# A change to a kernel

A Trainium2 kernel in Tile. Each change is traced through the code before it is run; then its result is given, and at the end why.

## The inputs

From the reference program:

~~~python
D_MODEL = 1024
BATCH = 1
SEQ = 512
DEPTH = 2
N_MEM = 256
HEAD_DIM = 64
MAIN_W = 3 * D_MODEL // 4
N_HEADS = MAIN_W // HEAD_DIM
MEM_HEADS = 4
MEM_W = D_MODEL - MAIN_W
MEM_HEAD_DIM = MEM_W // MEM_HEADS
MIX_W = MAIN_W + MEM_W
NSA_KV_HEADS = 1
NSA_KV_W = NSA_KV_HEADS * HEAD_DIM
CMP_LEN = 32
CMP_STRIDE = 16
CMP_HIDDEN = 4 * HEAD_DIM
SLC_BLOCK = 64
SLC_TOPK = 16
WINDOW = 512
NSA_Q_CHUNK = 64
FORCE_SCORE = 1.0e4
MOBA_BLOCK = 256
MOBA_TOPK = 3
MOBA_Q_CHUNK = 8
REL_BUCKETS = 32
REL_MAX_DIST = 128
D_FF = 2816
CONV_W = 3
N_A = DEPTH // 2
N_B = DEPTH - N_A
ALPHA = (2.0 * DEPTH) ** 0.25
BETA = (8.0 * DEPTH) ** -0.25
LN_EPS = 1e-5
NEG_INF = -1e30
TINY = 1e-30
A_IN_SIZES = (MAIN_W, NSA_KV_W, NSA_KV_W, NSA_KV_W, NSA_KV_W, NSA_KV_W, NSA_KV_W, 3 * N_HEADS, MEM_W)
A_IN = sum(A_IN_SIZES)
B_IN_SIZES = (MAIN_W, MEM_W)
B_IN = sum(B_IN_SIZES)
kernel_name = 'yoco_nsa_moba_hybrid'
_drawn_inputs = setup_inputs
def setup_inputs(seed: int = 0) -> dict:
    key = jax.random.key(seed)
    keys = iter(jax.random.split(key, 32))
    def nrm(shape, scale):
        return jax.random.normal(next(keys), shape, jnp.float32) * scale
    L = CMP_LEN * HEAD_DIM
    return {
        'x': nrm((BATCH, SEQ, D_MODEL), 1.0),
        'mem': nrm((BATCH, N_MEM, D_MODEL), 1.0),
        'rel_bias': nrm((REL_BUCKETS, N_HEADS), 0.5),
        'a_w_in': nrm((N_A, D_MODEL, A_IN), D_MODEL ** -0.5),
        'a_cmp_pe_k': nrm((N_A, CMP_LEN, HEAD_DIM), 0.1),
        'a_cmp_w1_k': nrm((N_A, L, CMP_HIDDEN), L ** -0.5),
        'a_cmp_w2_k': nrm((N_A, CMP_HIDDEN, HEAD_DIM), CMP_HIDDEN ** -0.5),
        'a_cmp_pe_v': nrm((N_A, CMP_LEN, HEAD_DIM), 0.1),
        'a_cmp_w1_v': nrm((N_A, L, CMP_HIDDEN), L ** -0.5),
        'a_cmp_w2_v': nrm((N_A, CMP_HIDDEN, HEAD_DIM), CMP_HIDDEN ** -0.5),
        'a_w_mem_kv': nrm((N_A, D_MODEL, 2 * MEM_W), D_MODEL ** -0.5),
        'a_w_out': nrm((N_A, MIX_W, D_MODEL), BETA * MIX_W ** -0.5),
        'shared_w_kv': nrm((D_MODEL, 2 * MAIN_W), D_MODEL ** -0.5),
        'b_w_in': nrm((N_B, D_MODEL, B_IN), D_MODEL ** -0.5),
        'b_w_mem_kv': nrm((N_B, D_MODEL, 2 * MEM_W), D_MODEL ** -0.5),
        'b_w_out': nrm((N_B, MIX_W, D_MODEL), BETA * MIX_W ** -0.5),
        'ln1_g': 1.0 + nrm((DEPTH, D_MODEL), 0.02),
        'ln1_b': nrm((DEPTH, D_MODEL), 0.02),
        'ln2_g': 1.0 + nrm((DEPTH, D_MODEL), 0.02),
        'ln2_b': nrm((DEPTH, D_MODEL), 0.02),
        'ffn_w_in': nrm((DEPTH, D_MODEL, 2 * D_FF), D_MODEL ** -0.5),
        'ffn_conv_w': nrm((DEPTH, CONV_W, D_FF), CONV_W ** -0.5),
        'ffn_conv_b': nrm((DEPTH, D_FF), 0.02),
        'ffn_w_out': nrm((DEPTH, D_FF, D_MODEL), BETA * D_FF ** -0.5),
    }
def setup_inputs(seed=0):
    import zlib
    import numpy as np
    out = dict(_drawn_inputs(seed))
    spreads = {}
    factors = {'a_cmp_pe_k': 8.0,
     'a_cmp_w1_k': 3.391,
     'a_cmp_w2_k': 3.375,
     'a_cmp_pe_v': 5.397,
     'a_w_mem_kv': 2.944,
     'b_w_mem_kv': 2.916,
     'ffn_conv_b': 8.0}
    for name, (base, spread) in spreads.items():
        noise = np.random.default_rng([zlib.crc32(name.encode()), seed]).standard_normal(out[name].shape)
        drawn = base * np.exp(spread * noise) if base else spread * noise
        out[name] = jnp.asarray(drawn.astype(out[name].dtype))
    for name, factor in factors.items():
        out[name] = (out[name] * factor).astype(out[name].dtype)
    return out
~~~

## The kernel

This version passes the check below. Parts that the changes do not touch are left out, as marked.

~~~python
import math
from contextlib import ExitStack
import numpy as np
import concourse.bass as bass
import concourse.tile as tile
from concourse import mybir
from concourse.masks import make_identity
F = mybir.dt.float32
R = mybir.dt.float32r
I32 = mybir.dt.int32
AF = mybir.ActivationFunctionType
ALU = mybir.AluOpType
AX = mybir.AxisListType
D = 1024
S = 512
NT = 4
KC = 8
NH = 12
DH = 64
NMEM = 256
NMH = 4
# ... lines 22 to 28 left out
NREV = 640
NASC = 608
OFF = (0, 128, 384, 768)
def _bucket(n):
    n = np.maximum(n, 0)
    nf = np.maximum(n, 1).astype(np.float32)
    large = 16 + (np.log(nf / np.float32(16)) / np.float32(math.log(128 / 16))
                  * np.float32(16)).astype(np.int32)
    return np.where(n < 16, n, np.minimum(large, 31))
def _onehot():
    dist = np.concatenate([511 - np.arange(NREV), np.arange(NASC) - 127])
    oh = np.zeros((33, NREV + NASC), np.float32)
    row = np.where(dist >= 0, _bucket(dist), 32)
    oh[row, np.arange(NREV + NASC)] = 1.0
    return oh
SBUF = dict(raw=(2, 1024), hi=(4, 1024), lo=(4, 1024), nat=(4, 1024), xh=(1, 4096), xl=(1, 4096),
            o=(1, 4096), v=(2, 2560), pt=(6, 512), p=(4, 1312), kj=(4, 1024), kl=(2, 1024), qq=(5, 512),
            T=(2, 512), pc=(2, 512), ot=(1, 512))
# ... lines 47 to 53 stand in the diff
        self.one = ctx.enter_context(tc.tile_pool(name="one", bufs=1))
        self.st = ctx.enter_context(tc.tile_pool(name="st", bufs=16))
# ... lines 56 to 61 stand in the diff
    def ps(self, tag):
        self.n += 1
        return self.pp[tag].tile([128, 512], F, name=f"ps{tag}_{self.n}", tag=tag)
    def small(self, n, dt=F):
        self.n += 1
        if n <= 4:
            return self.s4.tile([128, 4], dt, name=f"s4_{self.n}", tag="s4")[:, 0:n]
        return self.st.tile([128, 16], dt, name=f"st_{self.n}", tag="st")[:, 0:n]
    def hi(self, dst, src):
        self.nc.scalar.activation(dst, src, AF.Copy)
    def lo(self, dst, src, hi):
        self.nc.vector.tensor_sub(dst, src, hi.bitcast(F))
    def mm(self, o, l, r, start, stop):
        self.nc.tensor.matmul(o, l, r, start=start, stop=stop)
    def mm3(self, o, lh, ll, rh, rl, start, stop):
        self.mm(o, lh, rh, start, False)
        self.mm(o, lh, rl, False, False)
        self.mm(o, ll, rh, False, stop)
    def tr(self, o, i):
        self.nc.tensor.transpose(o, i, self.ident)
    def unit(self, src, k):
        raw, h, l = self.al("raw"), self.al("hi", R), self.al("lo", R)
        v = lambda t: t.rearrange("p (k m) -> p k m", k=k)
        self.nc.sync.dma_start(v(raw), src)
        self.hi(h, raw)
        self.lo_eng.tensor_sub(l, raw, h.bitcast(F))
        return v(h), v(l)
    def cols(self, w, c):
        return self.unit(w[:, c:c + 128].rearrange("(k p) m -> p k m", p=128), 8)
    def rows(self, w, r):
        h, l = self.unit(w[r:r + 128, :].unsqueeze(1), 1)
        return h[:, 0, :], l[:, 0, :]
    def projT(self, ps, w, n0=0, n1=S):
        for k in range(KC):
# ... lines 96 to 101 stand in the diff
            for k in range(4):
                self.tr(ps[:, 128 * k:128 * k + 128], self.nat[tb][:, (4 * half + k) * 128:(4 * half + k) * 128 + 128])
            v = ps.rearrange("p (k t) -> p k t", k=4)
            sl = (slice(None), slice(4 * half, 4 * half + 4), slice(tb * 128, tb * 128 + 128))
            self.hi(self.xh[sl], v)
            self.lo(self.xl[sl], v, self.xh[sl])
    def new_xT(self):
        self.xh = self.al("xh", R).rearrange("p (k t) -> p k t", k=KC)
        self.xl = self.al("xl", R).rearrange("p (k t) -> p k t", k=KC)
    def setup(self):
        nc, a = self.nc, self.a
        self.nat = [self.al("nat") for _ in range(NT)]
        for tb in range(NT):
            nc.sync.dma_start(self.nat[tb], a["x"][0, tb * 128:tb * 128 + 128, :])
        self.ident = self.one.tile([128, 128], F, name="ident")
        make_identity(nc, self.ident)
        self.i2 = self.one.tile([64, 32], F, name="i2")
# ... lines 119 to 125 stand in the diff
    def tables(self):
        nc, a = self.nc, self.a
        oh = self.al("p")
        rb = self.one.tile([33, NH], F, name="rb")
# ... lines 130 to 145 stand in the diff
        ps = self.ps("mm")
        for jj in range(31):
            c = NREV + 16 * (24 - jj) + 96
# ... lines 149 to 159 stand in the diff
        o, e = 64 * half, 64 - 64 * half
        self.nc.scalar.activation(t[o:o + 64, :], ps[o:o + 64, :], AF.Copy, scale=SC)
        self.nc.vector.scalar_tensor_tensor(t[e:e + 64, :], ps[o:o + 64, :], SC, t[o:o + 64, :].bitcast(F),
                                            op0=ALU.mult, op1=ALU.subtract)
        return t
    def k2(self, hi, lo, src, o):
        e = 64 - o
        self.hi(hi[o:o + 64], src)
        self.hi(hi[e:e + 64], src)
        self.lo(lo[o:o + 64], src, hi[o:o + 64])
        self.lo(lo[e:e + 64], src, hi[o:o + 64])
    def k2tile(self, ps, half, tag):
        t = self.al(tag, R)
        hi, lo = t[:, 0:S], t[:, S:2 * S]
        self.k2(hi, lo, ps[64 * half:64 * half + 64, :], 64 * half)
        return hi, lo
    def weights(self, sm, gate, n):
        nc = self.nc
        r = self.small(n)
        nc.vector.tensor_scalar(r, sm, TINY, None, op0=ALU.max)
        nc.vector.reciprocal(r, r)
# ... lines 181 to 229 stand in the diff
        mh = t[:, 0:2048].rearrange("p (k t) -> p k t", k=KC)
        ml = t[:, 2048:4096].rearrange("p (k t) -> p k t", k=KC)
        for b in range(2):
            raw = self.al("raw")
            nc.sync.dma_start(raw, a["mem"][0, b * 128:b * 128 + 128, :])
            for half in range(2):
                ps = self.ps("PT")
                for k in range(4):
                    self.tr(ps[:, 128 * k:128 * k + 128], raw[:, (4 * half + k) * 128:(4 * half + k) * 128 + 128])
                v = ps.rearrange("p (k t) -> p k t", k=4)
                sl = (slice(None), slice(4 * half, 4 * half + 4), slice(b * 128, b * 128 + 128))
                self.hi(mh[sl], v)
                self.lo(ml[sl], v, mh[sl])
        K2 = []
        for pair in range(2):
            wk = self.cols(w, 128 * pair)
            ps = self.ps("mm")
            for k in range(KC):
                self.mm3(ps[:, 0:NMEM], wk[0][:, k, :], wk[1][:, k, :], mh[:, k, :], ml[:, k, :], k == 0, k == KC - 1)
            kt = self.al("kj", R)
            for half in range(2):
                hi, lo = kt[:, 512 * half:512 * half + 256], kt[:, 512 * half + 256:512 * half + 512]
                self.k2(hi, lo, ps[64 * half:64 * half + 64, 0:NMEM], 64 * half)
                K2.append((hi, lo))
        V2 = self.al("kj", R).rearrange("p (b h e) -> p b h e", b=2, h=NMH)
        wv = [self.unit(w[512 * j:512 * j + 512, 256:512].rearrange("(k p) m -> p k m", p=128), 4) for j in range(2)]
        ps = self.ps("mm")
        for b in range(2):
            for k in range(KC):
                sl = slice(128 * b, 128 * b + 128)
                self.mm3(ps[:, 256 * b:256 * b + 256], mh[:, k, sl], ml[:, k, sl],
                         wv[k // 4][0][:, k % 4, :], wv[k // 4][1][:, k % 4, :], k == 0, k == KC - 1)
        pv = ps.rearrange("p (b h e) -> p b h e", b=2, h=NMH)
        for b in range(2):
            self.hi(V2[:, b, :, 0:64], pv[:, b])
            self.lo(V2[:, b, :, 64:128], pv[:, b], V2[:, b, :, 0:64])
        return K2, V2
    def mem_head(self, q2, k2, v2, h):
        nc = self.nc
        P = self.al("p")
        nm, sm = self.small(4), self.small(4)
        for half in range(2):
            ps = self.ps("S")
# ... lines 273 to 277 left out
            for i in (2 * half, 2 * half + 1):
                nc.scalar.activation(P[:, 256 * i:256 * i + 256], ps[:, 256 * (i % 2):256 * (i % 2) + 256], AF.Exp,
                                     bias=nm[:, i:i + 1], scale=-1.0, accum_out=sm[:, i:i + 1])
        r = self.small(4)
        nc.vector.reciprocal(r, sm)
        for i in range(NT):
            L = P[:, 256 * i:256 * i + 256]
            nc.gpsimd.tensor_scalar(L, L, r[:, i:i + 1], 1.0, op0=ALU.mult, op1=ALU.mult)
        O = self.ps("O")
        for c in range(2):
            ps, ph, pl = self.ps("PT"), self.al("pt", R), self.al("pt", R)
# ... lines 289 to 295 left out
    def mem_attention(self, K2, V2, w, c):
        self.o = None
        for pair in range(2):
            ps = self.projT(self.ps("mm"), self.cols(w, c + 128 * pair))
            if self.o is None:
                self.o = self.al("o").rearrange("p (k t) -> p k t", k=KC)
            q = [self.q2(ps, half) for half in range(2)]
            for half in range(2):
                self.mem_head(q[half], K2[2 * pair + half], V2, 2 * pair + half)
    def compress(self, ps, row, pe, w1, w2, is_k):
        nc = self.nc
        t = self.al("p")
        t2, bt, hid, hT = t[:, 0:512], t[:, 512:1024].rearrange("p (c n) -> p c n", c=16), t[0:64, 1024:1280], t[:, 0:64]
# ... lines 309 to 311 left out
        for half in range(2):
# ... lines 313 to 319 left out
        ph = self.ps("PT")
# ... lines 321 to 327 left out
        pt = self.ps("PT")
# ... lines 329 to 331 left out
        po = self.ps("PT")
# ... lines 333 to 337 left out
        else:
# ... lines 339 to 342 left out
            for hh in range(4):
                sl = slice(32 * hh, 32 * hh + 32)
                self.hi(self.vcz[sl, hh, 0:64], po[sl, 0:64])
                self.lo(self.vcz[sl, hh, 64:128], po[sl, 0:64], self.vcz[sl, hh, 0:64])
    def compressed_group(self, g, q2):
        nc = self.nc
        Sb = [self.ps("S").rearrange("p (j n) -> p j n", n=64) for _ in range(2)]
        for qb in range(NT):
            for hh in range(4):
                self.mm(Sb[qb // 2][:, 4 * (qb % 2) + hh, :], q2[hh][:, 128 * qb:128 * qb + 128], self.kc2, True, True)
        L = self.al("p")[:, 0:512].rearrange("p (j n) -> p j n", n=32)
        for qb in range(NT):
            nc.vector.tensor_add(L[:, 4 * qb:4 * qb + 4, :], Sb[qb // 2][:, 4 * (qb % 2):4 * (qb % 2) + 4, 0:32],
                                 self.C[:, 4 * g:4 * g + 4, 24 - 8 * qb:56 - 8 * qb])
        for half in range(2):
            sl = slice(8 * half, 8 * half + 8)
            nc.vector.tensor_add(L[:, sl, :], L[:, sl, :], Sb[half][:, :, 32:64])
        mn, sm = self.small(16), self.small(16)
        nc.vector.tensor_reduce(mn, L, axis=AX.X, op=ALU.min)
        nc.vector.tensor_sub(L, L, mn.unsqueeze(2).to_broadcast([128, 16, 32]))
        nc.scalar.activation(L, L, AF.Exp, scale=-1.0)
        nc.vector.tensor_reduce(sm, L, axis=AX.X, op=ALU.add)
        r = self.small(16)
        nc.vector.tensor_scalar(r, sm, TINY, None, op0=ALU.max)
        nc.vector.reciprocal(r, r)
        nc.vector.tensor_mul(r.rearrange("p (t h) -> p t h", t=NT), r.rearrange("p (t h) -> p t h", t=NT),
                             self.G[:, :, 4 * g:4 * g + 4, 0])
        nc.gpsimd.tensor_mul(L, L, r.unsqueeze(2).to_broadcast([128, 16, 32]))
        ps, ph, pl = self.ps("PT"), self.al("pc", R), self.al("pc", R)
        Lf = L.rearrange("p j n -> p (j n)")
        for qb in range(NT):
            self.tr(ps[:, 128 * qb:128 * qb + 128], Lf[:, 128 * qb:128 * qb + 128])
        self.hi(ph, ps)
        self.lo(pl, ps, ph)
        return ph, pl
    def out_part(self, w, chunks, tb, first, last):
        nc = self.nc
        n = len(chunks)
        t = self.al("kj", R)[:, 0:256 * n].rearrange("p (s k t) -> p s k t", s=2, k=n)
        for k0 in range(0, n, 2):
            c = chunks[k0]
            src = self.o[:, c:c + 2, 128 * tb:128 * tb + 128]
            self.hi(t[:, 0, k0:k0 + 2, :], src)
            self.lo(t[:, 1, k0:k0 + 2, :], src, t[:, 0, k0:k0 + 2, :])
        for half in range(2):
            sl = slice(512 * half, 512 * half + 512)
            ps = self.ps("S" if last and tb % 2 else "mm")
            for k in range(n):
# ... lines 391 to 396 stand in the diff
        self.nc.sync.dma_start(bt, b[l:l + 1, :].to_broadcast([128, D]))
        return gt, bt
    def rstd(self, tb):
        nc = self.nc
        x = self.nat[tb]
        st, mv, y, t = self.small(12), self.small(2), self.small(1), self.small(1)
        for half in range(2):
# ... lines 404 to 406 left out
        nc.vector.tensor_scalar(v, v, EPS, None, op0=ALU.add)
        nc.vector.tensor_scalar(y.bitcast(I32), v.bitcast(I32), 1, None, op0=ALU.logical_shift_right)
        nc.vector.tensor_scalar(y.bitcast(I32), y.bitcast(I32), -1, 0x5F3759DF, op0=ALU.mult, op1=ALU.add)
        for _ in range(3):
            nc.vector.scalar_tensor_tensor(t, y, v, y, op0=ALU.mult, op1=ALU.mult)
            nc.vector.tensor_scalar(t, t, -0.5, 1.5, op0=ALU.mult, op1=ALU.add)
            nc.vector.tensor_mul(y, y, t)
        return mv[:, 0:1], y
    def norm_out(self, tb, gt, bt):
        nc = self.nc
        mu, y = self.rstd(tb)
        for half in range(2):
            c = slice(512 * half, 512 * half + 512)
            x = self.nat[tb][:, c]
# ... lines 421 to 447 stand in the diff
        win, wout = a["ffn_w_in"][l], a["ffn_w_out"][l]
        h = []
        t = self.al("o")
        h += [t[:, 512 * j:512 * j + 512] for j in range(8)]
        for _ in range(2):
            t = self.al("v")
            h += [t[:, 512 * j:512 * j + 512] for j in range(5)]
        h += [self.al("pt") for _ in range(4)]
        def gate(f, pa, pb):
            c = self.al("qq")
            w = self.cw[:, l, :]
            nc.scalar.activation(c, pa, AF.Identity, scale=w[:, 3 * f + 2:3 * f + 3], bias=self.cb[:, l, f:f + 1])
            nc.vector.scalar_tensor_tensor(c[:, 1:S], pa[:, 0:S - 1], w[:, 3 * f + 1:3 * f + 2], c[:, 1:S],
                                           op0=ALU.mult, op1=ALU.add)
            nc.vector.scalar_tensor_tensor(c[:, 2:S], pa[:, 0:S - 2], w[:, 3 * f:3 * f + 1], c[:, 2:S],
                                           op0=ALU.mult, op1=ALU.add)
            nc.scalar.activation(c, c, AF.Gelu_apprx_tanh)
            nc.vector.tensor_mul(h[f], c, pb)
        def wab(f):
            return self.cols(win, 128 * f), self.cols(win, DFF + 128 * f)
        w = [wab(f) for f in range(2)]
        p = [(self.ps("S"), self.ps("mm")) for f in range(2)]
        for half in range(2):
            for f in range(2):
                for j in range(2):
                    self.projT(p[f][j], w[f][j], 256 * half, 256 * half + 256)
        for f in range(2):
            gate(f, *p[f])
        for f in range(2, NF):
            wa, wb = wab(f)
            pa, pb = self.ps("S"), self.ps("mm")
            self.projT(pa, wa)
            self.projT(pb, wb)
            gate(f, pa, pb)
        gt, bt = self.gb(a["ln2_g"], a["ln2_b"], l)
        y = [[self.ps(t) for t in ts] for ts in (("PT", "PT"), ("mm", "mm"), ("S", "S"), ("S", "O"))]
        if not last:
            self.new_xT()
        def prep(f):
            t = self.al("kj", R)
            self.hi(t[:, 0:S], h[f])
            self.lo(t[:, S:2 * S], h[f], t[:, 0:S])
            return t[:, 0:S], t[:, S:2 * S], self.rows(wout, 128 * f)
        def acc(f, tb, hh, hl, w):
            sl = slice(128 * tb, 128 * tb + 128)
            for half in range(2):
                c = slice(512 * half, 512 * half + 512)
                self.mm3(y[tb][half], hh[:, sl], hl[:, sl], w[0][:, c], w[1][:, c], f == 0, f == NF - 1)
        TAIL = 4
        for f in range(NF - TAIL):
            e = prep(f)
            for tb in (1, 0, 2, 3) if f == 0 else range(NT):
                acc(f, tb, *e)
        es = [prep(f) for f in range(NF - TAIL, NF)]
        for tb in range(NT):
            for f in range(NF - TAIL, NF):
                acc(f, tb, *es[f - NF + TAIL])
            for half in range(2):
                c = slice(512 * half, 512 * half + 512)
                nc.vector.scalar_tensor_tensor(self.nat[tb][:, c], self.nat[tb][:, c], ALPHA, y[tb][half],
                                               op0=ALU.mult, op1=ALU.add)
# ... lines 509 to 533 stand in the diff
        V2 = vt[:, 0:1024].rearrange("p (t b e) -> p t b e", t=NT, b=2)
        self.vcz = vt[:, 1024:1536].rearrange("p (h e) -> p h e", h=4)
        self.kc2 = vt[:, 1536:1600]
        self.G = self.one.tile([128, NT, NH, 3], F, name="G")
        raw, sh, sl = self.al("p"), self.al("p", R), self.al("p", R)
        rv, hv, lv = (t.rearrange("p (k m) -> p k m", k=KC) for t in (raw, sh, sl))
        nc.sync.dma_start(rv[:, :, 0:64], w[:, 960:1024].rearrange("(k p) m -> p k m", p=128))
        nc.sync.dma_start(rv[:, :, 64:164], w[:, 1088:1188].rearrange("(k p) m -> p k m", p=128))
        self.hi(sh, raw)
        self.lo(sl, raw, sh)
        for tb in range(NT):
            ps = self.ps("mm")
            t = slice(128 * tb, 128 * tb + 128)
            for k in range(KC):
                self.mm3(ps[:, 0:164], self.xh[:, k, t], self.xl[:, k, t], hv[:, k, :], lv[:, k, :], k == 0, k == KC - 1)
            pv = ps[:, 0:128].rearrange("p (b e) -> p b e", b=2)
            self.hi(V2[:, tb, :, 0:64], pv)
            self.lo(V2[:, tb, :, 64:128], pv, V2[:, tb, :, 0:64])
            nc.scalar.activation(self.G[:, tb].rearrange("p h c -> p (h c)"), ps[:, 128:164], AF.Tanh, scale=0.5)
# ... lines 553 to 558 stand in the diff
        pek, pev = aux[:, 1088:1104], aux[:, 1104:1120]
        for j in range(2):
            nc.sync.dma_start(w2k[:, :, 64 * j:64 * j + 64], a["a_cmp_w2_k"][0].rearrange("(k p) e -> p k e", p=128))
        nc.sync.dma_start(w2v, a["a_cmp_w2_v"][0].rearrange("(k p) e -> p k e", p=128))
        nc.sync.dma_start(pek, a["pe_k"])
# ... lines 564 to 596 stand in the diff
        for j, c in enumerate((c0, c1)):
            self.nc.sync.dma_start(v(raw)[:, :, 64 * j:64 * j + 64], w[:, c:c + 64].rearrange("(k p) m -> p k m", p=128))
        self.hi(h, raw)
        self.lo(l, raw, h)
        return v(h), v(l)
    def layer1(self):
        a = self.a
        self.lo_eng = self.nc.gpsimd
# ... lines 605 to 611 stand in the diff
                ps = self.ps("mm")
                t = slice(128 * tb, 128 * tb + 128)
                for k in range(KC):
# ... lines 615 to 646 stand in the diff
        self.ffn(0, False)
        self.layer1()
        self.ffn(1, True)
def trunk_body(tc, a):
    with ExitStack() as ctx:
        Trunk(tc, ctx, a).run()
_PLAIN = ("x", "mem", "rel_bias", "a_w_in", "a_cmp_w1_k", "a_cmp_w2_k", "a_cmp_w1_v", "a_cmp_w2_v", "a_w_mem_kv",
          "a_w_out", "shared_w_kv", "b_w_in", "b_w_mem_kv", "b_w_out", "ln1_g", "ln1_b", "ln2_g", "ln2_b",
          "ffn_w_in", "ffn_w_out")
def layout(inputs):
    arr = {k: np.ascontiguousarray(inputs[k]) for k in _PLAIN}
    for s in "kv":
        pe = np.asarray(inputs[f"a_cmp_pe_{s}"]).reshape(16, 128)
        arr[f"pe_{s}"] = np.ascontiguousarray(pe.T)
    cw = np.asarray(inputs["ffn_conv_w"]).reshape(2, 3, NF, 128).transpose(3, 0, 2, 1)
# ... lines 662 to 669 stand in the diff
    import concourse.bacc as bacc
    from concourse.bass_utils import run_bass_kernel_spmd
    nc = bacc.Bacc("TRN2", target_bir_lowering=False, num_devices=1)
    arr = layout(inputs)
    aps = {k: nc.dram_tensor(f"in_{k}_dram", v.shape, mybir.dt.from_np(v.dtype), kind="ExternalInput").ap()
           for k, v in arr.items()}
    aps["out"] = nc.dram_tensor("out_0_dram", (1, S, D), F, kind="ExternalOutput").ap()
    with tile.TileContext(nc, schedule_with_timeline_sim=True) as tc:
        trunk_body(tc, aps)
    r = run_bass_kernel_spmd(nc, [{f"in_{k}_dram": v for k, v in arr.items()}], core_ids=[0])
    return r.results[0]["out_0_dram"]
~~~

## The check

Each version is built for the chip and then run in the instruction-level simulator with its race detector on. The run must end, and the outputs must be finite and agree with the reference within bounds. A version can fail by a data race, a semaphore race, a deadlock, NaN or inf, wrong values, a read of memory that it has not written, or a refusal by the build. The simulator fills memory that was never written with NaN and refuses most reads of bytes that still belong to an earlier tile. Tile gives a tile its slot at its first write; tiles of one tag take their slots in the order in which the code first writes them, while other ready work may be reordered; a deadlock over slots is found when the kernel is built.

## Change 1, to the kernel above

~~~diff
--- before.py
+++ after.py
@@ -47,7 +47,7 @@
 PSUM = dict(S=3, PT=2, O=1, mm=2)
 class Trunk:
     def __init__(self, tc, ctx, a):
-        self.nc, self.a, self.n = tc.nc, a, 0
+        self.nc, self.a, self.n, self.queue = tc.nc, a, 0, []
         self.sb = {t: ctx.enter_context(tc.tile_pool(name=f"s_{t}", bufs=b)) for t, (b, _) in SBUF.items()}
         self.pp = {t: ctx.enter_context(tc.tile_pool(name=f"p_{t}", bufs=b, space=bass.MemoryType.PSUM))
                    for t, b in PSUM.items()}
@@ -56,6 +56,19 @@
         self.s4 = ctx.enter_context(tc.tile_pool(name="s4", bufs=24))
         self.lo_eng = self.nc.gpsimd
         self.dr = ctx.enter_context(tc.tile_pool(name="dr", bufs=1, space=bass.MemoryType.DRAM))
+    def later(self, gen):
+        self.queue.append(gen)
+        return gen
+    def fill(self):
+        while self.queue:
+            try:
+                next(self.queue[0])
+                return
+            except StopIteration:
+                self.queue.pop(0)
+    def finish(self, gen):
+        while gen in self.queue:
+            self.fill()
     def al(self, tag, dt=F):
         self.n += 1
         return self.sb[tag].tile([128, SBUF[tag][1]], dt, name=f"{tag}_{self.n}", tag=tag)
@@ -96,6 +109,11 @@
             self.mm3(ps[:, n0:n1], w[0][:, k, :], w[1][:, k, :],
                      self.xh[:, k, n0:n1], self.xl[:, k, n0:n1], k == 0, k == KC - 1)
         return ps
+    def projT_steps(self, ps, w):
+        for k in range(KC):
+            self.mm3(ps, w[0][:, k, :], w[1][:, k, :], self.xh[:, k, :], self.xl[:, k, :], k == 0, k == KC - 1)
+            if k == 3:
+                yield
     def to_xT(self, tb):
         for half in range(2):
             ps = self.ps("PT")
@@ -119,7 +137,6 @@
         nc.vector.tensor_add(self.i2, self.ident[0:64, 0:32], self.ident[0:64, 32:64])
         self.cw = self.one.tile([128, 2, NF * 3], F, name="cw")
         self.cb = self.one.tile([128, 2, NF], F, name="cb")
-        self.lnT = self.one.tile([128, 4, 2, KC], F, name="lnT")
         self.new_xT()
         for tb in range(NT):
             self.to_xT(tb)
@@ -130,16 +147,15 @@
         nc.vector.memset(rb[32:33, :], -BIG)
         nc.sync.dma_start(rb[0:32, :], a["rel_bias"])
         nc.sync.dma_start(oh[0:33, 0:NREV + NASC], a["onehot"])
-        rt = self.al("p")
+        rt = self.one.tile([NH, NREV], F, name="rt")
         for c0, c1 in ((0, 512), (512, NREV)):
             ps = self.ps("mm")
             self.mm(ps[0:NH, 0:c1 - c0], rb, oh[0:33, c0:c1], True, True)
             nc.scalar.activation(rt[0:NH, c0:c1], ps[0:NH, 0:c1 - c0], AF.Copy, scale=-1.0)
         nc.sync.dma_start(self.cw, a["conv_w"])
         nc.sync.dma_start(self.cb, a["conv_b"])
-        nc.sync.dma_start(self.lnT, a["ln_T"])
         self.B = self.dr.tile([NH, 128, NREV], F, name="bias_rows")
-        nc.sync.dma_start(self.B, rt[0:NH, 0:NREV].unsqueeze(1).to_broadcast([NH, 128, NREV]))
+        self.rt = rt
         self.aux = self.al("v")
         self.C = self.aux[:, 0:NH * 56].rearrange("p (h j) -> p h j", h=NH)
         nc.gpsimd.memset(self.C[:, :, 31:56], BIG)
@@ -149,11 +165,13 @@
             self.mm(ps[:, jj * NH:jj * NH + NH], oh[0:33, c:c + 128], rb, True, True)
         nc.scalar.activation(self.C[:, :, 0:31].rearrange("p h j -> p j h"),
                              ps[:, 0:31 * NH].rearrange("p (j h) -> p j h", h=NH), AF.Copy, scale=-1.0)
-    def bias_tile(self, h):
+    def bias_rows(self, h):
+        self.nc.sync.dma_start(self.B[h:h + 1], self.rt[h:h + 1, :].unsqueeze(1).to_broadcast([1, 128, NREV]))
+    def bias_tile(self, h, c0=0):
         t = self.al("T")
-        src = bass.AP(tensor=self.B.tensor, offset=self.B.offset + h * 128 * NREV + 127,
-                      ap=[[NREV - 1, 128], [1, 512]])
-        self.nc.sync.dma_start(t, src)
+        src = bass.AP(tensor=self.B.tensor, offset=self.B.offset + h * 128 * NREV + 127 + c0,
+                      ap=[[NREV - 1, 128], [1, 512 - c0]])
+        self.nc.sync.dma_start(t[:, c0:512], src)
         return t
     def q2(self, ps, half):
         t = self.al("qq", R)
@@ -181,49 +199,51 @@
         if gate is not None:
             nc.vector.tensor_mul(r, r, gate)
         return r
-    def out_head(self, O, h):
+    def out_head(self, O, h, qs=range(NT)):
         t = self.al("ot")
-        self.nc.scalar.activation(t[0:64, :], O[64:128, :], AF.Copy)
+        c = slice(128 * qs[0], 128 * qs[-1] + 128)
+        self.nc.scalar.activation(t[0:64, c], O[64:128, c], AF.Copy)
         o = 64 * (h % 2)
-        self.nc.vector.tensor_add(self.o[o:o + 64, h // 2, :], O[0:64, :], t[0:64, :])
-    def causal(self, q2, k2, T, gate, v, O, start, stop):
-        nc = self.nc
-        A, B, Cb = self.ps("S"), self.ps("S"), self.ps("S")
-        dst = (A[:, 0:128], B[:, 0:256], A[:, 128:512], Cb[:, 0:512])
+        self.nc.vector.tensor_add(self.o[o:o + 64, h // 2, c], O[0:64, c], t[0:64, c])
+    def causal(self, q2, k2, T, gate, v, O, start, stop, qs=range(NT)):
+        nc = self.nc
+        slots = {NT: ((0, 0), (1, 0), (0, 128), (2, 0)), 0: ((0, 0), (0, 128)), 2: ((0, 0), (1, 0))}
+        slots = slots[NT if len(qs) == NT else qs[0]]
+        bank = [self.ps("S") for _ in range(max(b for b, _ in slots) + 1)]
+        dst = {i: bank[b][:, c:c + 128 * (i + 1)] for i, (b, c) in zip(qs, slots)}
         P = self.al("p")
+        L = {i: P[:, OFF[i]:OFF[i] + 128 * (i + 1)] for i in qs}
         nm, sm = self.small(4), self.small(4)
-        for i in range(NT):
-            n = 128 * (i + 1)
+        for i in qs:
             for j in range(2):
-                self.mm(dst[i], q2[:, 128 * i:128 * i + 128], k2[j][:, 0:n], j == 0, j == 1)
-        for i in range(NT):
-            n = 128 * (i + 1)
-            L = P[:, OFF[i]:OFF[i] + n]
-            nc.vector.tensor_tensor_reduce(L, dst[i], T[:, 384 - 128 * i:512], op0=ALU.add, op1=ALU.min,
+                self.mm(dst[i], q2[:, 128 * i:128 * i + 128], k2[j][:, 0:128 * (i + 1)], j == 0, j == 1)
+        for i in qs:
+            nc.vector.tensor_tensor_reduce(L[i], dst[i], T[:, 384 - 128 * i:512], op0=ALU.add, op1=ALU.min,
                                            scale=1.0, scalar=BIG, accum_out=nm[:, i:i + 1])
-        for i in range(NT):
-            L = P[:, OFF[i]:OFF[i] + 128 * (i + 1)]
-            nc.scalar.activation(L, L, AF.Exp, bias=nm[:, i:i + 1], scale=-1.0, accum_out=sm[:, i:i + 1])
-        r = self.weights(sm, gate, 4)
-        for i in range(NT):
-            L = P[:, OFF[i]:OFF[i] + 128 * (i + 1)]
-            nc.gpsimd.tensor_scalar(L, L, r[:, i:i + 1], 1.0, op0=ALU.mult, op1=ALU.mult)
-        banks = (((0, 0),), ((1, 0), (3, 384)), ((2, 0),))
+        self.fill()
+        for i in qs:
+            nc.scalar.activation(L[i], L[i], AF.Exp, bias=nm[:, i:i + 1], scale=-1.0, accum_out=sm[:, i:i + 1])
+        b = slice(qs[0], qs[-1] + 1)
+        r = self.weights(sm[:, b], None if gate is None else gate[:, b], len(qs))
+        for i in qs:
+            nc.gpsimd.tensor_scalar(L[i], L[i], r[:, i - qs[0]:i - qs[0] + 1], 1.0, op0=ALU.mult, op1=ALU.mult)
+        banks = {NT: ((0,), (1, 3), (2,)), 0: ((0, 1),), 2: ((0, 1), (2, 3))}[NT if len(qs) == NT else qs[0]]
         for group in banks:
             ps, ph, pl = self.ps("PT"), self.al("pt", R), self.al("pt", R)
-            end = 0
-            for c, o in group:
-                for i in range(c, NT):
-                    self.tr(ps[:, o + 128 * (i - c):o + 128 * (i - c) + 128],
-                            P[:, OFF[i] + 128 * c:OFF[i] + 128 * c + 128])
-                end = o + 128 * (NT - c)
+            end, cols = 0, []
+            for c in group:
+                own = [i for i in qs if i >= c]
+                for j, i in enumerate(own):
+                    self.tr(ps[:, end + 128 * j:end + 128 * j + 128], L[i][:, 128 * c:128 * c + 128])
+                cols.append((c, 128 * own[0], end, end + 128 * len(own)))
+                end += 128 * len(own)
             self.hi(ph[:, 0:end], ps[:, 0:end])
             self.lo(pl[:, 0:end], ps[:, 0:end], ph[:, 0:end])
-            for c, o in group:
-                n = 128 * (NT - c)
-                last = stop and c == 2
-                self.mm(O[:, 128 * c:S], v(c), ph[:, o:o + n], start and c == 0, False)
-                self.mm(O[:, 128 * c:S], v(c), pl[:, o:o + n], False, last)
+            for c, q0, e0, e1 in cols:
+                o = O[:, q0:128 * qs[-1] + 128]
+                last = stop and group is banks[-1] and c == group[-1]
+                self.mm(o, v(c), ph[:, e0:e1], start and c == 0, False)
+                self.mm(o, v(c), pl[:, e0:e1], False, last)
     def mem_kv(self, w):
         nc, a = self.nc, self.a
         t = self.al("o", R)
@@ -391,6 +411,8 @@
                 self.mm3(ps, t[:, 0, k, :], t[:, 1, k, :], w[k][0][:, sl], w[k][1][:, sl], k == 0, k == n - 1)
             nc.vector.scalar_tensor_tensor(self.nat[tb][:, sl], self.nat[tb][:, sl], ALPHA if first else 1.0, ps,
                                            op0=ALU.mult, op1=ALU.add)
+            if not last and (n > 2 or half):
+                yield
     def gb(self, g, b, l):
         gt, bt = self.al("p")[:, 0:D], self.al("p")[:, 0:D]
         self.nc.sync.dma_start(gt, g[l:l + 1, :].to_broadcast([128, D]))
@@ -421,27 +443,15 @@
             nc.vector.scalar_tensor_tensor(x, x, mu, gt[:, c], op0=ALU.subtract, op1=ALU.mult)
             nc.vector.scalar_tensor_tensor(x, x, y, bt[:, c], op0=ALU.mult, op1=ALU.add)
             nc.sync.dma_start(self.a["out"][0, 128 * tb:128 * tb + 128, c], x)
-    def norm_xT(self, tb, gt, bt, j):
+    def norm_xT(self, tb, gt, bt):
         nc = self.nc
         mu, y = self.rstd(tb)
-        nmr = self.small(1)
-        nc.vector.scalar_tensor_tensor(nmr, mu, -1.0, y, op0=ALU.mult, op1=ALU.mult)
-        z = self.al("p")[:, 0:D]
-        nc.scalar.activation(z, self.nat[tb], AF.Identity, scale=y, bias=nmr)
-        for half in range(2):
-            ps, xt = self.ps("PT"), self.al("qq")
-            for k in range(4):
-                kk = 4 * half + k
-                sl = slice(128 * k, 128 * k + 128)
-                self.tr(ps[:, sl], z[:, 128 * kk:128 * kk + 128])
-                nc.scalar.activation(xt[:, sl], ps[:, sl], AF.Identity, scale=self.lnT[:, j, 0, kk:kk + 1],
-                                     bias=self.lnT[:, j, 1, kk:kk + 1])
-            v = xt.rearrange("p (k t) -> p k t", k=4)
-            sl = (slice(None), slice(4 * half, 4 * half + 4), slice(tb * 128, tb * 128 + 128))
-            self.hi(self.xh[sl], v)
-            self.lo(self.xl[sl], v, self.xh[sl])
-        nc.gpsimd.tensor_mul(self.nat[tb], z, gt)
-        nc.gpsimd.tensor_add(self.nat[tb], self.nat[tb], bt)
+        for half in range(2):
+            c = slice(512 * half, 512 * half + 512)
+            x = self.nat[tb][:, c]
+            nc.vector.scalar_tensor_tensor(x, x, mu, gt[:, c], op0=ALU.subtract, op1=ALU.mult)
+            nc.vector.scalar_tensor_tensor(x, x, y, bt[:, c], op0=ALU.mult, op1=ALU.add)
+        self.to_xT(tb)
     def ffn(self, l, last):
         nc, a = self.nc, self.a
         self.lo_eng = nc.vector
@@ -509,25 +519,23 @@
             if last:
                 self.norm_out(tb, gt, bt)
             else:
-                self.norm_xT(tb, gt, bt, 2 * l + 1)
+                self.norm_xT(tb, gt, bt)
     def mix_part(self, w, chunks, first):
         w = [self.rows(w, 128 * k) for k in chunks]
         for tb in range(NT):
-            self.out_part(w, chunks, tb, first, False)
-    def mix_end(self, w, chunks, l):
+            yield from self.out_part(w, chunks, tb, first, False)
+    def mix_end(self, w, chunks, l, tbs, state):
         a = self.a
-        gt, bt = self.gb(a["ln1_g"], a["ln1_b"], l)
-        w = [self.rows(w, 128 * k) for k in chunks]
-        self.new_xT()
-        for tb in range(NT):
-            self.out_part(w, chunks, tb, False, True)
-            self.norm_xT(tb, gt, bt, 2 * l)
+        if not state:
+            state["gb"] = self.gb(a["ln1_g"], a["ln1_b"], l)
+            state["w"] = [self.rows(w, 128 * k) for k in chunks]
+            self.new_xT()
+        for tb in tbs:
+            yield from self.out_part(state["w"], chunks, tb, False, tb >= 2)
+            self.norm_xT(tb, *state["gb"])
     def layer0(self):
         nc, a = self.nc, self.a
         w = a["a_w_in"][0]
-        K2m, V2m = self.mem_kv(a["a_w_mem_kv"][0])
-        self.tables()
-        self.mem_attention(K2m, V2m, w, 1188)
         ps = self.projT(self.ps("mm"), self.pairs(w, 896, 1024))
         k2 = [self.k2tile(ps, half, "kl") for half in range(2)]
         vt = self.al("v", R)
@@ -553,6 +561,7 @@
         Gf = self.G.rearrange("p t h c -> p (t h c)")
         nc.vector.tensor_scalar(Gf, Gf, 0.5, 0.5, op0=ALU.mult, op1=ALU.add)
         nc.vector.memset(self.G[0:31, 0, :, 0], 0.0)
+        self.tables()
         aux = self.aux
         w2k = aux[:, 700:956].rearrange("p (k e) -> p k e", k=2)
         w2v = aux[:, 960:1088].rearrange("p (k e) -> p k e", k=2)
@@ -564,33 +573,52 @@
         nc.sync.dma_start(pev, a["pe_v"])
         nc.gpsimd.memset(self.vcz.bitcast(F), 0.0)
         ps = self.projT(self.ps("mm"), self.cols(w, 768))
+        K2m, V2m = self.mem_kv(a["a_w_mem_kv"][0])
+        self.mem_attention(K2m, V2m, w, 1188)
         self.compress(ps, 0, pek, a["a_cmp_w1_k"][0], w2k, True)
         self.compress(ps, 64, pev, a["a_cmp_w1_v"][0], w2v, False)
         q = {}
         def project(pair):
-            ps = self.projT(self.ps("mm"), self.cols(w, 128 * pair))
+            ps = self.ps("mm")
+            yield from self.projT_steps(ps, self.cols(w, 128 * pair))
             q[2 * pair], q[2 * pair + 1] = self.q2(ps, 0), self.q2(ps, 1)
-        project(0)
-        project(1)
-        for g in range(3):
-            for hh in range(4):
-                h = 4 * g + hh
-                if h == 5:
-                    self.mix_part(a["a_w_out"][0], (6, 7, 0, 1), True)
-                if h == 9:
-                    self.mix_part(a["a_w_out"][0], (2, 3), False)
-                T = self.bias_tile(h)
-                O = self.ps("O")
-                for br in range(2):
-                    self.causal(q[h], k2[br], T, self.G[:, :, h, 1 + br], lambda c: V2[:, c, br, :], O, br == 0, False)
-                if hh == 0:
-                    pc = self.compressed_group(g, [q[4 * g + j] for j in range(4)])
-                self.mm(O, self.vcz[:, hh, :], pc[0], False, False)
-                self.mm(O, self.vcz[:, hh, :], pc[1], False, True)
-                self.out_head(O, h)
-                if g < 2 and hh in (1, 3):
-                    project(2 * g + 2 + hh // 2)
-        self.mix_end(a["a_w_out"][0], (4, 5), 0)
+            yield
+        def head(h, g, qs, T):
+            O = self.ps("O")
+            for br in range(2):
+                self.causal(q[h], k2[br], T, self.G[:, :, h, 1 + br], lambda c: V2[:, c, br, :], O, br == 0, False, qs)
+            if g not in pc:
+                pc[g] = self.compressed_group(g, [q[4 * g + j] for j in range(4)])
+            c = slice(128 * qs[0], 128 * qs[-1] + 128)
+            self.mm(O[:, c], self.vcz[:, h % 4, :], pc[g][0][:, c], False, False)
+            self.mm(O[:, c], self.vcz[:, h % 4, :], pc[g][1][:, c], False, True)
+            self.out_head(O, h, qs)
+        pc = {}
+        wo = a["a_w_out"][0]
+        for h in range(2):
+            self.bias_rows(h)
+        steps = [self.later(project(p)) for p in range(6)]
+        for h in range(8):
+            if h % 4 == 0:
+                self.finish(steps[h // 2 + 1])
+            if h == 4:
+                self.later(self.mix_part(wo, (6, 7, 0, 1), True))
+            self.bias_rows(h + 2)
+            head(h, h // 4, range(NT), self.bias_tile(h))
+        self.finish(steps[5])
+        self.tail_heads(head, self.later(self.mix_part(wo, (2, 3), False)), wo, 0)
+    def tail_heads(self, head, prior, wo, l):
+        for h in range(8, NH):
+            if l == 0 and h + 2 < NH:
+                self.bias_rows(h + 2)
+            head(h, 2, range(0, 2), self.bias_tile(h, 256))
+        state = {}
+        end = self.later(self.mix_end(wo, (4, 5), l, range(2), state))
+        for h in range(8, NH):
+            head(h, 2, range(2, NT), self.bias_tile(h))
+        self.finish(end)
+        for _ in self.mix_end(wo, (4, 5), l, range(2, NT), state):
+            pass
     def pairs(self, w, c0, c1):
         raw, h, l = self.al("raw"), self.al("hi", R), self.al("lo", R)
         v = lambda t: t.rearrange("p (k m) -> p k m", k=KC)
@@ -605,7 +633,7 @@
         w, wkv = a["b_w_in"][0], a["shared_w_kv"]
         K2m, V2m = self.mem_kv(a["b_w_mem_kv"][0])
         def values(g):
-            V = self.al("v", R)[:, 0:2048].rearrange("p (t h e) -> p t h e", t=NT, h=4)
+            VV = V[g] = self.al("v", R)[:, 0:2048].rearrange("p (t h e) -> p t h e", t=NT, h=4)
             wv = [self.unit(wkv[512 * j:512 * j + 512, 768 + 256 * g:1024 + 256 * g].rearrange("(k p) m -> p k m", p=128), 4)
                   for j in range(2)]
             for tb in range(NT):
@@ -615,32 +643,45 @@
                     self.mm3(ps[:, 0:256], self.xh[:, k, t], self.xl[:, k, t],
                              wv[k // 4][0][:, k % 4, :], wv[k // 4][1][:, k % 4, :], k == 0, k == KC - 1)
                 pv = ps[:, 0:256].rearrange("p (h e) -> p h e", h=4)
-                self.hi(V[:, tb, :, 0:64], pv)
-                self.lo(V[:, tb, :, 64:128], pv, V[:, tb, :, 0:64])
-            return V
+                self.hi(VV[:, tb, :, 0:64], pv)
+                self.lo(VV[:, tb, :, 64:128], pv, VV[:, tb, :, 0:64])
+                yield
         q, k2, V = {}, {}, {}
         def project(pair):
-            ps = self.projT(self.ps("mm"), self.cols(wkv, 128 * pair))
+            ps = self.ps("mm")
+            yield from self.projT_steps(ps, self.cols(wkv, 128 * pair))
             k2[2 * pair], k2[2 * pair + 1] = self.k2tile(ps, 0, "kl"), self.k2tile(ps, 1, "kj")
-            ps = self.projT(self.ps("mm"), self.cols(w, 128 * pair))
+            yield
+            ps = self.ps("mm")
+            yield from self.projT_steps(ps, self.cols(w, 128 * pair))
             q[2 * pair], q[2 * pair + 1] = self.q2(ps, 0), self.q2(ps, 1)
-        V[0] = values(0)
+            yield
+        def head(h, g, qs, T):
+            O = self.ps("O")
+            self.causal(q[h], k2[h], T, None, lambda c: V[g][:, c, h % 4, :], O, True, True, qs)
+            self.out_head(O, h, qs)
+        wo = a["b_w_out"][0]
+        for _ in values(0):
+            pass
         self.mem_attention(K2m, V2m, w, 768)
-        project(0)
-        for h in range(NH):
-            if h % 2 == 0 and h < NH - 2:
-                project(h // 2 + 1)
+        steps = {}
+        steps[0] = self.later(project(0))
+        for h in range(8):
+            if h % 2 == 0:
+                self.finish(steps[h // 2])
+                steps[h // 2 + 1] = self.later(project(h // 2 + 1))
             if h in (2, 6):
-                V[h // 4 + 1] = values(h // 4 + 1)
-            if h == 5:
-                self.mix_part(a["b_w_out"][0], (6, 7, 0, 1), True)
-            if h == 9:
-                self.mix_part(a["b_w_out"][0], (2, 3), False)
-            T = self.bias_tile(h)
-            O = self.ps("O")
-            self.causal(q[h], k2[h], T, None, lambda c: V[h // 4][:, c, h % 4, :], O, True, True)
-            self.out_head(O, h)
-        self.mix_end(a["b_w_out"][0], (4, 5), 1)
+                vs = self.later(values(h // 4 + 1))
+            if h == 4:
+                self.finish(vs)
+                self.later(self.mix_part(wo, (6, 7, 0, 1), True))
+            head(h, h // 4, range(NT), self.bias_tile(h))
+            self.fill()
+            self.fill()
+        steps[5] = self.later(project(5))
+        self.finish(vs)
+        self.finish(steps[5])
+        self.tail_heads(head, self.later(self.mix_part(wo, (2, 3), False)), wo, 1)
     def run(self):
         self.setup()
         self.layer0()
@@ -662,8 +703,6 @@
     arr["conv_w"] = np.ascontiguousarray(cw).reshape(128, 2, NF * 3)
     cb = np.asarray(inputs["ffn_conv_b"]).reshape(2, NF, 128).transpose(2, 0, 1)
     arr["conv_b"] = np.ascontiguousarray(cb)
-    ln = np.stack([np.stack([np.asarray(inputs[f"ln{i}_{c}"]) for c in "gb"]) for i in (1, 2)])
-    arr["ln_T"] = np.ascontiguousarray(ln.reshape(2, 2, 2, KC, 128).transpose(4, 2, 0, 1, 3)).reshape(128, 4, 2, KC)
     arr["onehot"] = _onehot()
     return arr
 def kernel(**inputs):
~~~

### Trace

1. The hunks in order:
 - `__init__` gains `queue`, `later`, `fill`, `finish`.
 - `projT_steps` yields after k=3.
 - `lnT` goes.
 - `rt` moves from tag `p` to pool `one`, 640 floats. `bias_rows` writes DRAM `B` one row at a time, and `bias_tile` takes `c0`.
 - `out_head` and `causal` take `qs`, touching, among others, tags S, PT, p, pt, O, ot and s4.
 - `out_part`, `mix_part` and `mix_end` become generators.
 - `norm_xT` works in place, without `qq` and a `p` tile.
 - `layer0` calls `tables`, `mem_kv` and `mem_attention` later. `project` and `values` are queued.
 - `tail_heads` runs heads 8..11 in two passes.
 - `ln_T` leaves `layout`.

2. Does SBUF still hold it? The sum of bufs × width is 51328 floats, which is 205312 B. With 32 B padding `one` has ident 512, i2 128, cw 544, cb 192, rb 64, G 576 and rt 2560, which is 4576. `st` is 16·64 = 1024 and `s4` is 24·32 = 768. The total is 211680 B. The Trainium skill's SBUF page gives 224 − 16, about 208 KiB usable. It fits by about 1,200 B on the printed tiles. Omitted lines might hold another `one` tile, but none is visible.

3. Who writes `B` before each read? Rows 0 and 1 precede the loop, `bias_rows(h + 2)` gives 2..9 for h=0..7, and the tail gives 10 and 11 for h=8,9. Each row is traced before its `bias_tile`. The read of row h ends at 127·639 + 127 + 511 = 81791, below 128·640 = 81920, so it never enters row h+1, and the write of row h+2 is disjoint. Layer 1 reads finished rows. With `c0=256` only `t[:, 256:512]` is loaded; i=0 reads `T[:, 384:512]` and i=1 reads `T[:, 256:512]`. Nothing unwritten is read.

4. Do the score banks overlap? For qs=(0,1), `slots` gives bank 0 columns 0:128 and 128:384. For (2,3), bank 0 has 0:384 and bank 1 has 0:512. For all four: 0:128, bank 1 0:256, bank 0 128:512, bank 2 0:512. Within a shared bank the first pair of matmuls finishes before the next `start`. The Trainium skill's PSUM page says `first_mm` clears bits, not data, so the finished scores survive. No clash.

5. Are the `O` groups complete? In the full pass, c=0 starts O[:,0:512]; c=1 covers 128:512, c=3 384:512, c=2 256:512. In pass (0,1), c=0 has own=[0,1], source 0:256, and starts O[:,0:256]; c=1 uses source 256:384 into O[:,128:256]. In pass (2,3), group (0,1) uses 0:256 and 256:512, both into O[:,256:512], with `start` on c=0 only. Group (2,3) uses 0:256 and 256:384, into 256:512 and 384:512. Branch 1 in layer 0 has start False and the compressed part adds with the same column slice. `out_head` reads only that slice. Correct.

6. Small columns: `nm` and `sm` are filled only at i in qs; `weights` receives `sm[:, b]`, `gate[:, b]` and length 2, and `r[:, i - qs[0]]` indexes that result. For i=3, qs[0]=2 gives column 1. Fine.

7. Layer 0 queue by hand. `finish(steps[1])` runs p0 (2 steps) and p1 (2 steps), and the fifth fill pops p1 and traces half of p2. Head 0 branch 0 completes p2, so q4 and q5 are traced while q0 is still to be read. Is that a slot cycle? `qq` has 5 slots, so q5 waits for q0's release, which needs branch 1 and `compressed_group(0)`. Those need q0..q3, S, p, PT, pt, pc, O, s4 and st, none held by p2. They are ready work and can go ahead of q5.

8. The worst point is p4 and p5, traced in heads 1 to 3. q9 waits for q4 (head 4) and q11 for q6 (head 6). Both `mm` slots are then held by the p4 and p5 results. `mix_part` from head 4 wants `mm` and holds all four `hi`/`lo` slots. Heads 4 to 6 use no `mm`, `hi`, `lo` or `kj`. `compressed_group(1)` needs q7, which waits only for q2. Head 4 ends, q9 is written, and one `mm` slot frees. The chain points forward and has no cycle.

9. `q[h]` at trace time: `compressed_group(1)` needs q[4..7], and p3 ends at head 1 branch 0. `mix_part` with chunks 6,7,0,1 is queued at h=4, after heads 0..3 wrote `self.o`; its 8 yields use the 8 fills of heads 4..7. Chunks 2,3 follow head 7. `mix_end` for tb 0,1 reads columns 0:256 of chunks 4,5, all written by the first tail pass. The queue runs generators one after another, so the ALPHA update, the second part and the norm keep their order on `nat`.

10. Tail slots: `gb` holds two of four `p` slots, leaving two for P. `pc[2]` occupies the `pc` pair. The new `xh` waits for old readers, all traced earlier. q8..q11 take four of five `qq`, and `norm_xT` no longer uses that tag. In layer 1, k2[8], k2[10] fill `kl` and k2[9], k2[11] take two of four `kj`, leaving two for `out_part`.

11. Layer 1 queue: three fills per head. At h=2 p2 (4 steps) and `values(1)` queue; h=3 reaches tb 1; `finish(vs)` at h=4 ends it and starts p3. p3 ends in head 4, before head 6. Mix uses 3+3+2 fills, then p4 starts. `finish(vs)` and `finish(steps[5])` finish p4, `values(2)` and p5 before head 8. V[2] waits for V[0], whose readers end at head 3. kl for k2[10] waits for head 6, already traced. No stale name: `V[g]` is set on each generator's first step.

12. Moved setup: `raw, sh, sl` and `oh` are four `p` tiles, exactly the pool. `vt` and `aux` are the two `v` slots. The column-768 `ps` keeps one `mm` slot across `mem_kv` and `mem_attention`, which need one at a time; `compress`, partly left out, shows no `mm` use. `C` is written before `compressed_group`. In `ffn`, `to_xT(0)` needs PT, which tb 0's `y` frees after its update.

13. Forecast: no fault follows from the printed lines. The riskiest access is the early write of q9 and q11 with both `mm` slots held; it closes because heads 4 to 6 take only S, PT, p, pt, T and O. The SBUF margin of about 1,200 B and the unseen lines leave some doubt.

Verdict before the run: it passes the check (chance of passing: 82 in 100).

### Result

The version passed the check.

## Why change 1 passed

A near version read memory that it had not written, or went out of bounds:

~~~text
RuntimeError: Attempt to read data for sbuf tensor o_67_663 (id: 54) accessed memory that's potentially conflicting with
  - o_38_453 (line 74, 
~~~

From that version to this one:

~~~diff
--- before.py
+++ after.py
@@ -525,18 +525,13 @@
         for tb in range(NT):
             yield from self.out_part(w, chunks, tb, first, False)
-    def mix_end(self, w, chunks, l):
+    def mix_end(self, w, chunks, l, tbs, state):
         a = self.a
-        gt, bt = self.gb(a["ln1_g"], a["ln1_b"], l)
-        w = [self.rows(w, 128 * k) for k in chunks]
-        self.new_xT()
-        for tb in range(2):
-            yield from self.out_part(w, chunks, tb, False, False)
-            self.norm_xT(tb, gt, bt)
-        self.done = True
-        yield
-        for tb in range(2, NT):
-            for _ in self.out_part(w, chunks, tb, False, True):
-                pass
-            self.norm_xT(tb, gt, bt)
+        if not state:
+            state["gb"] = self.gb(a["ln1_g"], a["ln1_b"], l)
+            state["w"] = [self.rows(w, 128 * k) for k in chunks]
+            self.new_xT()
+        for tb in tbs:
+            yield from self.out_part(state["w"], chunks, tb, False, tb >= 2)
+            self.norm_xT(tb, *state["gb"])
     def layer0(self):
         nc, a = self.nc, self.a
@@ -618,8 +613,11 @@
                 self.bias_rows(h + 2)
             head(h, 2, range(0, 2), self.bias_tile(h, 256))
-        end = self.later(self.mix_end(wo, (4, 5), l))
+        state = {}
+        end = self.later(self.mix_end(wo, (4, 5), l, range(2), state))
         for h in range(8, NH):
             head(h, 2, range(2, NT), self.bias_tile(h))
         self.finish(end)
+        for _ in self.mix_end(wo, (4, 5), l, range(2, NT), state):
+            pass
     def pairs(self, w, c0, c1):
         raw, h, l = self.al("raw"), self.al("hi", R), self.al("lo", R)
~~~

The easiest place to break is the `mix_end` read of `self.o` for tb 2 and 3. Those columns, 256:512 of chunks 4 and 5, are written by `out_head` only in the second tail pass, one head at a time. Here the queued generator covers `range(2)`. The call `for _ in self.mix_end(wo, (4, 5), l, range(2, NT), state)` is traced after the last `head` and after `self.finish(end)`. `state` hands it the same `gb` tiles and weights and, being filled, keeps it from calling `new_xT` again, so it writes into the same new `self.xh`/`self.xl`.

The near version kept tb 2 and 3 in the queued generator, behind `self.done = True` and a bare `yield`. With n = 2 and `last` False, as for tb 0 and 1, `out_part` yields once per tb. The generator therefore pauses three times, and the fourth `fill` runs tb 2 and 3. In layer 0, `causal` fills twice per head, so that fill falls in head 9's second branch, before head 9's `out_head` and before heads 10 and 11. In layer 1 the fourth fill is head 11's, also before its `out_head`.

The message fits: a read of `o_67_663` meets bytes that still belong to `o_38_453`. Likely these are layer 0's attention output and the earlier `mem_kv` tile of tag `o`. The rule comes from the check: the simulator refuses most reads of bytes that still belong to an earlier tile.

On a chip. No chip run of this version is shown, and a pass in the simulator leaves that open.

The trace in hindsight. The forecast was right. Step 9 came closest: it checked tb 0 and 1 against the first tail pass. No step names the read of columns 256:512 for tb 2 and 3, or the direct loop after `self.finish(end)` that keeps it behind heads 8 to 11, so the main risk was left open. Step 13 says heads 4 to 6 "take only S, PT, p, pt, T and O"; head 4 also takes `pc` in `compressed_group(1)`, and each head takes `ot`. Its no-cycle finding survives, since neither is held by the waiting projections. The SBUF sum recounts to 211680 B with about 1,200 B spare. The pass settles the doubts over space and slot cycles at build. Step 2's total and step 12's words on `compress` rested on left-out lines.

To carry over. When work becomes generators advanced from inside other code, count the yields against the fill calls, and check that every tile slice each resumed segment reads is written before the earliest fill that can run it.
